# A change to a kernel

A Trainium2 kernel in Tile. Each change is traced through the code before it is run; then its result is given, and at the end why.

## The reference

~~~python
import math
import jax, jax.numpy as jnp
from jax import lax
import numpy as np
D_MODEL = 1024
BATCH = 1
SEQ = 512
DEPTH = 2
N_MIXERS = 2
N_HEADS = 4
QK_DIM = D_MODEL // (2 * N_HEADS)
V_DIM = D_MODEL // N_HEADS
CHUNK = 128
GATE_CAP = 15.0
CONV_WIDTH = 3
D_FF = 4 * D_MODEL
EPS = 1e-6
N_MLSTM_LAYERS = (DEPTH + 1) // 2
N_CONV_LAYERS = DEPTH // 2
QK_COLS = N_HEADS * QK_DIM
MLSTM_IN = 2 * QK_COLS + 2 * D_MODEL + 2 * N_HEADS
CONV_IN = 3 * D_MODEL
kernel_name = "hybrid_mlstm_shortconv_sqrelu"
def rms_norm(x, g):
    xf = x.astype(jnp.float32)
    y = xf * lax.rsqrt(jnp.mean(xf * xf, axis=-1, keepdims=True) + EPS)
    return (y * g.astype(jnp.float32)).astype(x.dtype)
def mlstm_mixer(x, w_in, b_gates, g_hnorm, w_out):
    B_, S, _ = x.shape
    nc = S // CHUNK
    proj = x @ w_in
    q, k, v, o, gates = jnp.split(
        proj, [QK_COLS, 2 * QK_COLS, 2 * QK_COLS + D_MODEL, 2 * QK_COLS + 2 * D_MODEL], axis=-1)
    f32 = jnp.float32
    q = q.astype(f32).reshape(B_, S, N_HEADS, QK_DIM).transpose(0, 2, 1, 3)
    k = (k.astype(f32) * (QK_DIM ** -0.5)).reshape(B_, S, N_HEADS, QK_DIM).transpose(0, 2, 1, 3)
    v = v.astype(f32).reshape(B_, S, N_HEADS, V_DIM).transpose(0, 2, 1, 3)
    gates = gates.astype(f32) + b_gates.astype(f32)
    gates = GATE_CAP * jnp.tanh(gates / GATE_CAP)
    ig = gates[..., :N_HEADS].transpose(0, 2, 1)
    logf = jax.nn.log_sigmoid(gates[..., N_HEADS:]).transpose(0, 2, 1)
    qc = q.reshape(B_, N_HEADS, nc, CHUNK, QK_DIM)
    kc = k.reshape(B_, N_HEADS, nc, CHUNK, QK_DIM)
    vc = v.reshape(B_, N_HEADS, nc, CHUNK, V_DIM)
    igc = ig.reshape(B_, N_HEADS, nc, CHUNK)
    bcum = jnp.cumsum(logf.reshape(B_, N_HEADS, nc, CHUNK), axis=-1)
    b_last = bcum[..., -1]
    log_w = b_last[..., None] - bcum + igc
    m_loc = jnp.max(log_w, axis=-1)
    w = jnp.exp(log_w - m_loc[..., None])
    kv_loc = jnp.einsum('bhcl,bhcld,bhcle->bhcde', w, kc, vc)
    n_loc = jnp.einsum('bhcl,bhcld->bhcd', w, kc)
    def step(carry, inp):
        C, n, m = carry
        bl, ml, kvl, nl = inp
        m_new = jnp.maximum(bl + m, ml)
        a = jnp.exp(bl + m - m_new)
        s = jnp.exp(ml - m_new)
        C_new = a[..., None, None] * C + s[..., None, None] * kvl
        n_new = a[..., None] * n + s[..., None] * nl
        return (C_new, n_new, m_new), (C, n, m)
    init = (jnp.zeros((B_, N_HEADS, QK_DIM, V_DIM), f32),
            jnp.zeros((B_, N_HEADS, QK_DIM), f32),
            jnp.zeros((B_, N_HEADS), f32))
    xs = (jnp.moveaxis(b_last, 2, 0), jnp.moveaxis(m_loc, 2, 0),
          jnp.moveaxis(kv_loc, 2, 0), jnp.moveaxis(n_loc, 2, 0))
    _, (C_prev, n_prev, m_prev) = lax.scan(step, init, xs)
    C_prev = jnp.moveaxis(C_prev, 0, 2)
    n_prev = jnp.moveaxis(n_prev, 0, 2)
    m_prev = jnp.moveaxis(m_prev, 0, 2)
    causal = jnp.tril(jnp.ones((CHUNK, CHUNK), dtype=bool))
    logD = bcum[..., :, None] - bcum[..., None, :] + igc[..., None, :]
    logD = jnp.where(causal, logD, -jnp.inf)
    log_inter = bcum + m_prev[..., None]
    m_t = jnp.maximum(jnp.max(logD, axis=-1), log_inter)
    Dm = jnp.exp(logD - m_t[..., None])
    scores = jnp.einsum('bhcld,bhcsd->bhcls', qc, kc) * Dm
    inter = jnp.exp(log_inter - m_t)
    num = (jnp.einsum('bhcls,bhcse->bhcle', scores, vc)
           + inter[..., None] * jnp.einsum('bhcld,bhcde->bhcle', qc, C_prev))
    den = jnp.sum(scores, axis=-1) + inter * jnp.einsum('bhcld,bhcd->bhcl', qc, n_prev)
    h = num / jnp.maximum(jnp.abs(den), jnp.exp(-m_t))[..., None]
    h = h.reshape(B_, N_HEADS, S, V_DIM).transpose(0, 2, 1, 3)
    h = h * lax.rsqrt(jnp.mean(h * h, axis=-1, keepdims=True) + EPS)
    h = h * g_hnorm.astype(f32).reshape(N_HEADS, V_DIM)
    h = jax.nn.sigmoid(o.astype(f32)) * h.reshape(B_, S, D_MODEL)
    return h.astype(x.dtype) @ w_out
def short_conv_mixer(x, w_in, w_conv, w_out):
    proj = x @ w_in
    bgate, cgate, xh = jnp.split(proj, 3, axis=-1)
    u = cgate * xh
    conv = lax.conv_general_dilated(
        u, w_conv[:, None, :].astype(u.dtype), window_strides=(1,),
        padding=[(CONV_WIDTH - 1, 0)],
        dimension_numbers=('NWC', 'WIO', 'NWC'),
        feature_group_count=D_MODEL)
    return (bgate * conv) @ w_out
def sqrelu_mlp(x, w_up, w_down):
    h = jax.nn.relu(x @ w_up)
    return (h * h) @ w_down
def setup_inputs(seed: int = 0) -> dict:
    key = jax.random.key(seed)
    ks = jax.random.split(key, 12)
    f32 = jnp.float32
    x = jax.random.normal(ks[0], (BATCH, SEQ, D_MODEL), f32)
    norm_g = 1.0 + 0.05 * jax.random.normal(ks[1], (DEPTH, 4, D_MODEL), f32)
    w_in_mlstm = jax.random.normal(ks[2], (N_MLSTM_LAYERS, D_MODEL, MLSTM_IN), f32) * D_MODEL ** -0.5
    i_bias = -3.0 + 0.1 * jax.random.normal(ks[3], (N_MLSTM_LAYERS, N_HEADS), f32)
    f_bias = (jnp.linspace(3.0, 6.0, N_HEADS, dtype=f32)[None, :]
              + 0.1 * jax.random.normal(ks[4], (N_MLSTM_LAYERS, N_HEADS), f32))
    b_gates_mlstm = jnp.concatenate([i_bias, f_bias], axis=-1)
    g_hnorm = 1.0 + 0.05 * jax.random.normal(ks[5], (N_MLSTM_LAYERS, D_MODEL), f32)
    w_out_mlstm = jax.random.normal(ks[6], (N_MLSTM_LAYERS, D_MODEL, D_MODEL), f32) * D_MODEL ** -0.5
    w_in_conv = jax.random.normal(ks[7], (N_CONV_LAYERS, D_MODEL, CONV_IN), f32) * D_MODEL ** -0.5
    w_conv = jax.random.normal(ks[8], (N_CONV_LAYERS, CONV_WIDTH, D_MODEL), f32) * CONV_WIDTH ** -0.5
    w_out_conv = jax.random.normal(ks[9], (N_CONV_LAYERS, D_MODEL, D_MODEL), f32) * D_MODEL ** -0.5
    w_mlp_up = jax.random.normal(ks[10], (DEPTH, D_MODEL, D_FF), f32) * D_MODEL ** -0.5
    w_mlp_down = jax.random.normal(ks[11], (DEPTH, D_FF, D_MODEL), f32) * D_FF ** -0.5
    return {"x": x, "norm_g": norm_g, "w_in_mlstm": w_in_mlstm, "b_gates_mlstm": b_gates_mlstm,
            "g_hnorm": g_hnorm, "w_out_mlstm": w_out_mlstm, "w_in_conv": w_in_conv,
            "w_conv": w_conv, "w_out_conv": w_out_conv, "w_mlp_up": w_mlp_up,
            "w_mlp_down": w_mlp_down}
def reference(x, norm_g, w_in_mlstm, b_gates_mlstm, g_hnorm, w_out_mlstm, w_in_conv,
              w_conv, w_out_conv, w_mlp_up, w_mlp_down):
    for i in range(DEPTH):
        g = norm_g[i]
        j = i // N_MIXERS
        h = rms_norm(x, g[0])
        if i % N_MIXERS == 0:
            h = mlstm_mixer(h, w_in_mlstm[j], b_gates_mlstm[j], g_hnorm[j], w_out_mlstm[j])
        else:
            h = short_conv_mixer(h, w_in_conv[j], w_conv[j], w_out_conv[j])
        x = x + rms_norm(h, g[1])
        h = sqrelu_mlp(rms_norm(x, g[2]), w_mlp_up[i], w_mlp_down[i])
        x = x + rms_norm(h, g[3])
    return x
_drawn_inputs = setup_inputs
def setup_inputs(seed=0):
    import zlib
    import numpy as np
    out = dict(_drawn_inputs(seed))
    spreads = {}
    factors = {}
    for name, (base, spread) in spreads.items():
        noise = np.random.default_rng([zlib.crc32(name.encode()), seed]).standard_normal(out[name].shape)
        drawn = base * np.exp(spread * noise) if base else spread * noise
        out[name] = __import__('jax').numpy.asarray(drawn.astype(out[name].dtype))
    for name, factor in factors.items():
        out[name] = (out[name] * factor).astype(out[name].dtype)
    return out
~~~

## The kernel

This version passes the check below. Parts that the changes do not touch are left out, as marked.

~~~python
from contextlib import ExitStack
import concourse.bass as bass
import concourse.tile as tile
from concourse import mybir
from concourse.masks import make_identity
from concourse._compat import with_exitstack
F32 = mybir.dt.float32
F32R = mybir.dt.float32r
BF16 = mybir.dt.bfloat16
AF = mybir.ActivationFunctionType
ALU = mybir.AluOpType
P = 128
D = 1024
S = 512
NT = S // P
KO = D // P
H = 4
DK = 128
DV = 256
VA = DV + 1
QK = H * DK
FF = 4 * D
G = 4
CAP = 15.0
EPS = 1e-6
NU = 15
NHB = 4
NRAW = 7
NT2 = 8
LATE = 10.4
BLOCK = 5.2
PROD = 2.86
AHEAD = 3
# ... lines 34 to 49 left out
):
    nc = tc.nc
    x2, out2 = x[0], out[0]
    const = ctx.enter_context(tc.tile_pool(name="const", bufs=1))
    big = ctx.enter_context(tc.tile_pool(name="big", bufs=1))
    ps = ctx.enter_context(tc.tile_pool(name="ps", bufs=1, space=bass.MemoryType.PSUM))
    dram = ctx.enter_context(tc.tile_pool(name="dram", bufs=1, space=bass.MemoryType.DRAM))
    def psum(tag, bufs):
        return ps.tile([P, 512], F32, tag=tag, name=tag, bufs=bufs)
    def pu():
        return psum("pu", 4)
    def pd():
        return psum("pd", 2)
    def pt():
        return psum("pt", 2)
    def half_kb(dtype=F32, n=512):
        return big.tile([P, n], dtype, tag="t2", name="t2", bufs=NT2)
    def split(dst_hi, dst_lo, src):
        hi = nc.scalar.copy(dst_hi, src)
        lo = nc.vector.tensor_tensor(
            out=dst_lo, in0=src, in1=dst_hi.bitcast(F32), op=ALU.subtract
        )
        return hi.ins, lo.ins
    def unit(shape, dtype=F32):
        return big.tile([P] + shape, dtype, tag="u", name="u", bufs=NU)
    def pair(dtype=F32R):
        return big.tile([P, 2, 2, 2, 256], dtype, tag="hb", name="hb", bufs=NHB)
    def raw_tile(shape, dtype=F32):
        return big.tile([P] + shape, dtype, tag="raw", name="raw", bufs=NRAW)
    def load(src, a):
        raw = raw_tile([1024])
        nc.sync.dma_start(raw.rearrange("p (a b) -> p a b", a=a), src)
        return raw
    def piece(src, a):
        return halved(load(src, a), a)
    def halved(raw, a):
        w = unit([2, 1024], F32R)
        split(w[:, 0, :], w[:, 1, :], raw)
        return w.rearrange("p s (a b) -> p s a b", a=a)
    def cols_piece(wm, c0):
        return piece(wm[:, c0 : c0 + P].rearrange("(ko p) m -> p ko m", p=P), KO)
    def mm3(o, lhs, rhs, first, last):
        lh, ll = lhs
        rh, rl = rhs
        nc.tensor.matmul(o, lh, rh, start=first, stop=False, skip_group_check=True)
        nc.tensor.matmul(o, lh, rl, start=False, stop=False, skip_group_check=True)
        nc.tensor.matmul(o, ll, rh, start=False, stop=last, skip_group_check=True)
    def rows_of(hT, k, t):
        c = (t % 2) * P
        return [hT[k // 2][:, i, t // 2, k % 2, c : c + P] for i in range(2)]
    def proj_T(o, w, xT, t0, t1):
        for ko in range(KO):
            if ko % 2 == 0:
                step(BLOCK * (t1 - t0) / NT / 4)
            mm3(
                o[:, t0 * P : t1 * P],
                (w[:, 0, ko, :], w[:, 1, ko, :]),
                [xT.f[i][ko // 4][:, ko % 4, t0 * P : t1 * P] for i in range(2)],
                ko == 0,
                ko == KO - 1,
            )
    queue = []
    def put_off(us, fn):
        queue.append([us, fn])
    def step(us):
        for item in queue:
            item[0] -= us
        while queue and queue[0][0] <= 0:
            queue.pop(0)[1]()
    def flush(n=0):
        while len(queue) > n:
            queue.pop(0)[1]()
    ident = const.tile([P, P], F32, name="ident")
    make_identity(nc, ident)
    mhalf = const.tile([P, 2], F32, name="mhalf")
    nc.vector.memset(mhalf, -0.5)
    def gain(i, k):
        g = const.tile([P, D], F32, tag="gain", name="gain", bufs=2)
        nc.gpsimd.dma_start(g, norm_g[i, k].partition_broadcast(P))
        return g
    def small(n=1):
        return const.tile([P, n], F32, tag="small", name="small", bufs=16)
    def rstd_of(ms, n=2):
        r = small()
        nc.vector.scalar_tensor_tensor(
            out=r, in0=ms[:, 0:1], scalar=EPS, in1=ms[:, 1:2], op0=ALU.add, op1=ALU.add
        )
        for i in range(2, n):
            nc.vector.tensor_tensor(out=r, in0=r, in1=ms[:, i : i + 1], op=ALU.add)
        nc.gpsimd.tensor_tensor(out=r, in0=r, in1=mhalf[:, 0:1], op=ALU.pow)
        return r
    def junk(n):
        return big.tile([P, n], BF16, tag="junk", name="junk", bufs=1)
    def part_ms(src, ms, i):
        n = src.shape[-1]
        nc.scalar.activation(
            junk(n), src, AF.Square, scale=float(D) ** -0.5, accum_out=ms[:, i : i + 1]
        )
    class Plain:
        def __init__(self):
            self.f = [[unit([4, S], F32R) for _ in range(2)] for _ in range(2)]
        def take(self, t, q, tp):
            c = slice(t * P, (t + 1) * P)
            return split(
                self.f[0][q][:, :, c], self.f[1][q][:, :, c], tp.rearrange("p (k n) -> p k n", k=4)
            )
    class Seven:
        def __init__(self):
            self.f = {}
            self.keep = [None, None]
            self.first = None
        def part(self, name, c, src):
            if name not in self.f:
                self.f[name] = unit([2, 4, 256], F32R)
            f = self.f[name]
            split(f[:, 0, :, c], f[:, 1, :, c], src)
        def take(self, t, q, tp):
            c = slice((t % 2) * P, (t % 2 + 1) * P)
            a = tp.rearrange("p (k n) -> p k n", k=4)
            if t < 2:
                if t == 0:
                    self.keep[q] = raw_tile([4, 256])
                self.part(("a11", "a12")[q], c, a)
                nc.scalar.copy(self.keep[q][:, :, c], a)
                return
            if q == 0:
                self.first = a
                return
            tt = nc.vector.tensor_tensor
            k0, k1 = (k[:, :, c] for k in self.keep)
            def temp():
                return half_kb().rearrange("p (k n) -> p k n", k=4)
            p1, r3 = temp(), temp()
            self.part("a22", c, a)
            nc.scalar.copy(p1, a)
            tt(out=p1, in0=self.first, in1=p1, op=ALU.subtract)
            tt(out=r3, in0=self.first, in1=k0, op=ALU.subtract)
            self.part("p1", c, p1)
            tt(out=k0, in0=k0, in1=p1, op=ALU.subtract)
            self.part("n2", c, k0)
            self.part("r3", c, r3)
            tt(out=k1, in0=k1, in1=k0, op=ALU.subtract)
            self.part("p4", c, k1)
    def halves(n=2):
        return [slice(i * D // n, (i + 1) * D // n) for i in range(n)]
    def pre_norm(t, xt, g, xT, late):
        ms = small(2)
        for hf, hs in enumerate(halves()):
            part_ms(xt[:, hs], ms, hf)
        r = rstd_of(ms)
        xns = []
        for hs, gh in zip(halves(), g if isinstance(g, list) else [g[:, hs] for hs in halves()]):
            xn = half_kb()
            ins = nc.vector.scalar_tensor_tensor(
# ... lines 204 to 206 left out
        def turn():
            for q, xn in enumerate(xns):
                tp = pt()
                for k in range(4):
                    nc.tensor.transpose(
                        tp[:, k * P : (k + 1) * P], xn[:, k * P : (k + 1) * P], ident
                    )
                last = xT.take(t, q, tp)
            return last
        if late is None:
            return ins.ins, turn
        put_off(late, turn)
    def add_normed(yg, ms, xt, store):
        r = rstd_of(ms, len(yg))
        for hs, y in yg:
            nc.vector.scalar_tensor_tensor(
                out=xt[:, hs], in0=y, scalar=r, in1=xt[:, hs], op0=ALU.mult, op1=ALU.add
            )
            if store is not None:
                nc.sync.dma_start(store[:, hs], xt[:, hs])
    def last_product(wm, r0, hT, g, tail, accs=None, ends=False, ahead=None):
        flush()
        ws = {}
# ... lines 230 to 234 left out
        def ks(o, t, cs, k0, k1):
            hf, c0 = divmod(cs.start, 512)
            n = cs.stop - cs.start
            for k in range(k0, k1):
                w = ws[hf][k // 2]
                mm3(
                    o[:, 0:n],
                    rows_of(hT, k, t),
                    (w[:, 0, k % 2, c0 : c0 + n], w[:, 1, k % 2, c0 : c0 + n]),
                    k == 0,
                    k == KO - 1,
                )
        def done(o, t, cs):
            n = cs.stop - cs.start
            step(BLOCK * n / 512)
            i = len(ygs[t])
            if i == 0:
                mss[t] = small(len(parts[t]))
            yg = half_kb(n=n) if accs is None else accs[t][:, cs]
            ygs[t].append((cs, yg))
            last = i == len(parts[t]) - 1
            o = o[:, 0:n]
            if accs is None:
                part_ms(o, mss[t], i)
                nc.vector.tensor_tensor(out=yg, in0=o, in1=g[:, cs], op=ALU.mult)
            else:
                y = accs[t][:, cs]
                nc.vector.tensor_tensor(out=y, in0=y, in1=o, op=ALU.add)
                part_ms(y, mss[t], i)
                eng = nc.vector if ends and t == NT - 1 else nc.gpsimd
                eng.tensor_tensor(out=yg, in0=y, in1=g[:, cs], op=ALU.mult)
            if last:
                tail(t, ygs[t], mss[t])
        for hf in range(2):
            ws[hf] = [
                piece(
                    wm[r0 + 2 * i * P : r0 + 2 * (i + 1) * P, halves()[hf]].rearrange(
                        "(k p) m -> p k m", p=P
                    ),
# ... lines 274 to 276 left out
            ]
            os = [pd() for _ in range(2)]
            first = KO - 2 if hf == 0 else 0
            for t in range(2):
                ks(os[t], t, parts[t][hf], 0, first)
            for t in range(2):
                ks(os[t], t, parts[t][hf], first, KO)
                done(os[t], t, parts[t][hf])
        for t in range(2, NT):
            if ahead is not None:
                ahead()
            for cs in parts[t]:
                o = pd()
                ks(o, t, cs, 0, KO)
                done(o, t, cs)
    wi = w_in_mlstm[0]
    xT = Plain()
    def token_tiles():
        ts = [unit([2, D]) for _ in range(NT // 2)]
        return [ts[t // 2][:, t % 2, :] for t in range(NT)]
    xs = token_tiles()
    def load_x(t):
        nc.sync.dma_start(xs[t], x2[t * P : (t + 1) * P, :])
    v = [None] * NT
    def v_src(hf, i):
        c0 = 2 * QK + hf * 512
        return wi[2 * i * P : 2 * (i + 1) * P, c0 : c0 + 512].rearrange("(k p) m -> p k m", p=P)
    def v_half(hf, ws, before, after):
        for t in range(NT):
            before(t)
            o = pu()
            for ko in range(KO):
                if ko % 2 == 0:
                    step(BLOCK / 4)
                mm3(
                    o,
                    [xT.f[i][ko // 4][:, ko % 4, t * P : (t + 1) * P] for i in range(2)],
                    (ws[ko // 2][:, 0, ko % 2, :], ws[ko // 2][:, 1, ko % 2, :]),
                    ko == 0,
                    ko == KO - 1,
                )
            if hf == 0:
                if t % 2 == 0:
                    v[t : t + 2] = [unit([2, H, VA])] * 2
                v[t] = v[t][:, t % 2]
                nc.gpsimd.memset(v[t][:, :, DV : DV + 1], 1.0)
            nc.scalar.copy(
                v[t][:, 2 * hf : 2 * hf + 2, 0:DV], o.rearrange("p (h e) -> p h e", h=2)
            )
            after(t)
    grow = const.tile([1, D], F32, tag="gain", name="grow", bufs=2)
    nc.sync.dma_start(grow, norm_g[0, 0].rearrange("(one n) -> one n", one=1))
    for hs in halves():
        nc.sync.dma_start(xs[0][:, hs], x2[0:P, hs])
    raws = [load(v_src(0, i), 2) for i in range(2)]
    load_x(1)
    raws += [load(v_src(0, i), 2) for i in range(2, 4)]
    ones = const.tile([1, P], F32, name="ones")
    nc.vector.memset(ones, 1.0)
    g0 = const.tile([P, D], F32, tag="gain", name="gain", bufs=2)
    gps = [pu() for _ in range(2)]
    for hs, o in zip(halves(), gps):
        nc.tensor.matmul(o, ones, grow[:, hs], start=True, stop=True)
    normed, turn = pre_norm(0, xs[0], gps, xT, None)
    with tc.issue_after(normed):
        ws = [halved(raws[0], 2)]
    hi, lo = turn()
    def next_x(t):
        if t + 1 < NT:
            if t > 0:
                load_x(t + 1)
            pre_norm(t + 1, xs[t + 1], g0, xT, 2.6)
    with tc.issue_after(hi), tc.issue_after(lo):
        ws.append(halved(raws[1], 2))
        for hs, o in zip(halves(), gps):
            nc.scalar.copy(g0[:, hs], o)
        next_x(0)
        ws += [halved(raw, 2) for raw in raws[2:]]
    v_half(0, ws, lambda t: next_x(t) if t > 0 else None, lambda t: None)
    graw = raw_tile([KO, 2 * H])
    later = tc.keep_in_program_order
    later(
        nc.sync.dma_start(
            graw,
            wi[:, 2 * QK + 2 * D : 2 * QK + 2 * D + 2 * H].rearrange("(ko p) m -> p ko m", p=P),
        )
    )
    gw = raw_tile([KO, P], F32R)
    nc.gpsimd.memset(gw.bitcast(F32), 0.0)
    for e in range(2):
        split(
# ... lines 368 to 371 left out
    bg = const.tile([P, 1], F32, name="bg")
    nc.gpsimd.memset(bg, 0.0)
    bcol = b_gates[0].rearrange("(n one) -> n one", one=1)
    later(nc.sync.dma_start(bg[0:H, :], bcol[0:H]))
    later(nc.sync.dma_start(bg[32 : 32 + H, :], bcol[H : 2 * H]))
    bgc = const.tile([P, 1], F32, name="bgc")
    later(
        nc.vector.tensor_scalar(out=bgc, in0=bg, scalar1=1.0 / CAP, scalar2=None, op0=ALU.mult)
    )
# ... lines 381 to 384 left out
    for ko in range(KO):
        for part in range(2):
            nc.tensor.matmul(
                gp,
                gw[:, ko, :],
                xT.f[part][ko // 4][:, ko % 4, :],
                start=ko == 0 and part == 0,
                stop=ko == KO - 1 and part == 1,
            )
    def take_qk(i, o):
        h = i // 2
        if i % 2 == 0:
            if h % 2 == 0:
                qk[h : h + 2] = [pair(F32).rearrange("p a b c n -> p a (b c n)")] * 2
            qk[h] = qk[h][:, h % 2, :].rearrange("p (a n) -> p a n", a=2)
            nc.scalar.mul(qk[h][:, 1, :], o, float(DK) ** -0.5)
            kT[h] = qk[h][:, 1, :]
        else:
            nc.vector.tensor_copy(qk[h][:, 0, :], o)
            qT[h] = qk[h][:, 0, :]
    qkw = []
    def qk_blocks(i0, i1):
        for i in range(i0, i1):
            while len(qkw) < min(2 * H, i + 3):
                h, q = len(qkw) // 2, len(qkw) % 2
                qkw.append(cols_piece(wi, (0 if q else QK) + h * DK))
            o = pu()
            proj_T(o, qkw[i], xT, 0, NT)
            take_qk(i, o)
# ... lines 414 to 416 left out
    def rows():
        i = row_i[0]
        row_i[0] += 1
        return row_tiles[i // 4][0:H, i % 4, :]
    GR = 32 + H
# ... lines 422 to 444 left out
    M = rows()
    mprev = const.tile([H, NT + 1], F32, name="mprev")
# ... lines 447 to 456 left out
    def by_chunk(r):
        return r.rearrange("h (c l) -> h c l", l=P)
# ... lines 459 to 477 left out
    acol = const.tile([P, NT, H], F32, name="acol")
    nc.scalar.copy(acol, cp4[:, :, 0, 0:H])
    ecol = const.tile([P, NT, 3, H], F32, name="ecol")
# ... lines 481 to 486 left out
    dec = const.tile([P, NT, H], F32, name="dec")
    nc.vector.tensor_copy(dec.rearrange("p c h -> p (c h)"), dps[:, 0 : NT * H])
    M2 = big.tile([P, S], F32R, tag="t2", name="M2", bufs=NT2)[0:GR, :]
    nc.gpsimd.memset(M2.bitcast(F32), 0.0)
    split(M2[0:H, :], M2[32:GR, :], M)
    sel = big.tile([P, H, P], F32R, tag="t2", name="sel", bufs=NT2)[0:GR, :, :]
# ... lines 493 to 499 left out
    DT = pair(F32).rearrange("p a b c (d l) -> p (a b) (c d) l", l=P)
# ... lines 501 to 526 left out
    C = [None] * H
    Cs = unit([2, H, VA])
    def chunk_of(ts, c):
        if c % 2 == 0:
            ts[c : c + 2] = [raw_tile([2, S])] * 2
        ts[c] = ts[c][:, c % 2, :]
        return ts[c].rearrange("p (h l) -> p h l", h=H)
    def scores(c):
        cs = slice(c * P, (c + 1) * P)
        sp = pd()
        for h in range(H):
            nc.tensor.matmul(
                sp[:, h * P : (h + 1) * P], kT[h][:, cs], qT[h][:, cs], start=True, stop=True
            )
        nc.vector.tensor_tensor(
            out=chunk_of(Pm, c),
            in0=sp.rearrange("p (h l) -> p h l", h=H),
            in1=DT[:, :, c, :],
            op=ALU.mult,
        )
        if c < NT - 1:
            kp = pd()
            for h in range(H):
                nc.tensor.transpose(kp[:, h * P : (h + 1) * P], kT[h][:, cs], ident)
            nc.vector.tensor_tensor(
                out=chunk_of(kw, c),
                in0=kp.rearrange("p (h l) -> p h l", h=H),
                in1=ecol[:, c, 2, :].unsqueeze(2).broadcast_to([P, H, P]),
                op=ALU.mult,
            )
    def core(c, hf):
# ... lines 558 to 562 left out
        for h in range(2 * hf, 2 * hf + 2):
            ip = pt()
            nc.tensor.matmul(
                ip[:, 0:VA], Pm[c][:, h * P : (h + 1) * P], v[c][:, h, :], start=True, stop=True
            )
            if c == 0:
                nc.scalar.copy(comb[c][:, h, :], ip[:, 0:VA])
            else:
                ep = pd()
                nc.tensor.matmul(ep[:, 0:VA], qT[h][:, cs], C[h], start=True, stop=True)
                nc.scalar.mul(comb[c][:, h, :], ep[:, 0:VA], ecol[:, c, 0, h : h + 1])
                nc.vector.tensor_tensor(
                    out=comb[c][:, h, :], in0=comb[c][:, h, :], in1=ip[:, 0:VA], op=ALU.add
                )
            if c < NT - 1:
                vp = pd()
                nc.tensor.matmul(
                    vp[:, 0:VA], kw[c][:, h * P : (h + 1) * P], v[c][:, h, :], start=True, stop=True
                )
                Cn = Cs[:, c % 2, h, :]
                if c == 0:
                    nc.vector.tensor_copy(Cn, vp[:, 0:VA])
                else:
                    nc.vector.scalar_tensor_tensor(
                        out=Cn,
# ... lines 588 to 590 left out
                        op0=ALU.mult,
                        op1=ALU.add,
                    )
                C[h] = Cn
# ... lines 595 to 610 left out
        nc.vector.tensor_tensor(out=f, in0=f, in1=ms, op=ALU.mult)
        nc.vector.tensor_scalar(out=f, in0=f, scalar1=EPS, scalar2=None, op0=ALU.add)
        nc.gpsimd.tensor_tensor(out=f, in0=f, in1=mhalf, op=ALU.pow)
        nc.vector.tensor_tensor(out=f, in0=f, in1=r, op=ALU.mult)
        for i in range(2):
# ... lines 616 to 619 left out
    vrow = half_kb(n=P)[0:32, :]
    nc.sync.dma_start(vrow[0:24, :], w_conv[0].rearrange("k (j p) -> (k j) p", p=P))
    nc.sync.dma_start(vrow[24:32, :], g_hnorm[0].rearrange("(j p) -> j p", p=P))
    vps = pt()
    nc.tensor.transpose(vps[:, 0:32], vrow, ident[0:32, 0:32])
    vcol = const.tile([P, 32], F32, name="vcol")
    nc.vector.tensor_copy(vcol, vps[:, 0:32])
    hT = [None] * (KO // 2)
    def put_pair(ts, j, src):
        if j % 2 == 0:
            ts[j // 2] = pair()
        f = ts[j // 2]
        split(f[:, 0, :, j % 2, :], f[:, 1, :, j % 2, :], src.rearrange("p (a n) -> p a n", a=2))
    def take_o(j, o, late):
        sg = half_kb()
        nc.scalar.activation(sg, o, AF.Sigmoid)
        put_off(late, lambda: gated(j, sg))
    def gated(j, sg):
        h, e0 = j // 2, (j % 2) * P
        tp = pt()
        for c in range(NT):
            nc.tensor.transpose(tp[:, c * P : (c + 1) * P], comb[c][:, h, e0 : e0 + P], ident)
        pr = half_kb()
        nc.vector.scalar_tensor_tensor(
            out=pr, in0=tp, scalar=vcol[:, 24 + j : 25 + j], in1=sg, op0=ALU.mult, op1=ALU.mult
        )
        put_pair(hT, j, pr)
    def scores_and_core(t):
        scores(t)
        if t > 0:
            core(t - 1, 0)
    v_half(1, [piece(v_src(1, i), 2) for i in range(4)], lambda t: None, scores_and_core)
    for j in range(KO):
        w = cols_piece(wi, 2 * QK + D + j * P)
        o = pu()
        proj_T(o, w, xT, 0, NT)
        take_o(j, o, BLOCK if j < KO - 1 else 0)
        if j <= NT:
            core((j - 1) % NT, 0 if j == 0 else 1)
    xs = token_tiles()
    xd = [dram.tile([P, D], F32, name=f"xd{t}") for t in range(NT)]
    def fetch_x():
        xs[:] = token_tiles()
        for t in range(NT):
            nc.gpsimd.dma_start(xs[t], xd[t])
    def tail_to(gn, nxt):
        def tail(t, yg, ms2):
            if nxt is None:
                add_normed(yg, ms2, xs[t], out2[t * P : (t + 1) * P, :])
            else:
                add_normed(yg, ms2, xs[t], None)
                pre_norm(t, xs[t], gn, nxt, LATE)
                nc.gpsimd.dma_start(xd[t], xs[t])
        return tail
    for t in range(NT):
        load_x(t)
    xT2 = Seven()
    def prod(o, fw, fx, first):
        for p in range(4):
            step(PROD / 4)
            for u in range(2):
                mm3(
                    o[:, u * 256 : (u + 1) * 256],
                    [fw[:, i, p, u * P : (u + 1) * P] for i in range(2)],
                    [fx[:, i, p, :] for i in range(2)],
                    first and p == 0 and u == 0,
                    p == 3,
                )
    class Quad:
        def __init__(self, wm, c0, c1, xT, take, claim=lambda: None):
            self.wm, self.cols, self.xT, self.take = wm, (c0, c1), xT, take
            self.claim = claim
        def block(self, kh, nh):
            c = self.cols[nh]
            raw = raw_tile([4, 256])
            nc.sync.dma_start(
                raw,
                self.wm[kh * 512 : (kh + 1) * 512, c : c + 256].rearrange("(p q) m -> q p m", q=P),
            )
            return raw
        def factor(self, src):
            w = unit([2, 4, 256], F32R)
            split(w[:, 0], w[:, 1], src)
            return w
        def values(self):
            return by_tile(half_kb())
        def prepare(self):
            self.f1 = self.factor(self.block(0, 0))
        def prepare_more(self):
            self.f2 = self.factor(self.block(1, 0))
        def begin(self, bank):
            self.x, self.y = bank(), pu()
            prod(self.x, self.f1, self.xT.f["a11"], True)
            nc.scalar.mul(by_tile(self.y), by_tile(self.x), -1.0)
        def second(self):
            prod(self.x, self.f2, self.xT.f["a12"], False)
        def put_by(self):
            self.v = self.values()
            nc.scalar.copy(self.v, by_tile(self.x))
        def sums(self):
            tt = nc.vector.tensor_tensor
            a, b = self.block(0, 0), self.block(0, 1)
            tt(out=a, in0=a, in1=b, op=ALU.add)
            d = self.block(1, 1)
            t2 = raw_tile([4, 256])
            tt(out=t2, in0=a, in1=d, op=ALU.add)
            tt(out=b, in0=b, in1=d, op=ALU.add)
            c = self.block(1, 0)
            tt(out=c, in0=c, in1=t2, op=ALU.add)
            self.ts = c, a, t2, b, d
        def run_first(self):
            tt = nc.vector.tensor_tensor
            f = self.xT.f
            self.claim()
            o, z, y = pd(), pd(), self.y
            f4, f5, f6, f7, f3 = (self.factor(t) for t in self.ts)
            prod(o, f4, f["a22"], True)
            prod(z, f5, f["p1"], True)
            s5 = self.values()
            nc.scalar.copy(s5, by_tile(z))
            prod(y, f6, f["n2"], False)
            s2 = self.values()
            nc.scalar.copy(s2, by_tile(y))
            prod(z, f3, f["p4"], False)
            prod(y, f7, f["r3"], False)
            tt(out=s2, in0=by_tile(z), in1=s2, op=ALU.add)
            self.take(1, 0, s2, None)
            s3 = self.values()
            nc.scalar.mul(s3, by_tile(y), -1.0)
            tt(out=s5, in0=by_tile(y), in1=s5, op=ALU.add)
            self.take(1, 1, s5, None)
            self.take(0, 0, self.v, None)
            tt(out=s3, in0=by_tile(o), in1=s3, op=ALU.add)
            self.take(0, 1, s3, None)
        def run(self, begun):
            tt = nc.vector.tensor_tensor
            f = self.xT.f
            bank = pd if begun else pu
            self.claim()
            a, b = self.block(0, 0), self.block(0, 1)
            if not begun:
                self.f1 = self.factor(a)
                self.begin(pu)
            y = self.y
            tt(out=a, in0=a, in1=b, op=ALU.add)
            f5 = self.factor(a)
            z = bank()
            if not begun:
                prod(z, f5, f["p1"], True)
            d = self.block(1, 1)
            tt(out=a, in0=a, in1=d, op=ALU.add)
            f6 = self.factor(a)
            prod(y, f6, f["n2"], False)
            s5, s2 = self.values(), self.values()
            if begun:
                nc.scalar.copy(s2, by_tile(y))
                prod(z, f5, f["p1"], True)
            nc.scalar.copy(s5, by_tile(z))
            if not begun:
                nc.scalar.copy(s2, by_tile(y))
            c = self.block(1, 0)
            if not begun:
                self.f2 = self.factor(c)
                self.second()
                self.take(0, 0, self.values(), by_tile(self.x))
            tt(out=b, in0=b, in1=d, op=ALU.add)
            prod(y, self.factor(b), f["r3"], False)
            o = bank()
            nc.scalar.mul(by_tile(o), by_tile(y), -1.0)
            prod(z, self.factor(d), f["p4"], False)
            tt(out=s5, in0=by_tile(y), in1=s5, op=ALU.add)
            self.take(1, 1, s5, None)
            tt(out=s2, in0=by_tile(z), in1=s2, op=ALU.add)
            self.take(1, 0, s2, None)
            if begun:
                self.take(0, 0, self.v, None)
            tt(out=a, in0=a, in1=c, op=ALU.add)
            prod(o, self.factor(a), f["a22"], False)
            self.take(0, 1, self.values(), by_tile(o))
    def enter(quads):
        for qd in quads:
            qd.prepare()
        yield
        for qd in quads:
            qd.prepare_more()
        quads[0].sums()
        yield
        flush(2)
        for qd, bank in zip(quads, (pd, pd, pu)):
            qd.begin(bank)
        for qd in quads:
            qd.second()
            qd.put_by()
        flush()
    def by_tile(o):
        return o.rearrange("p (u n) -> p u n", u=2)
    def mlp(i, xT, gain_of, tail_of, ends=False, ahead=None):
        NG = FF // P // G
        hs = [None] * (FF // P // 2)
        def quad(g):
            def take(nh, half, c, o):
                j = 2 * g + nh
                if o is not None:
                    nc.scalar.activation(c, o, AF.Relu)
                else:
                    o = c
                nc.vector.scalar_tensor_tensor(
                    out=c, in0=o, scalar=0.0, in1=c, op0=ALU.max, op1=ALU.mult
                )
                if hs[j] is None:
                    hs[j] = pair()
                split(hs[j][:, 0, half], hs[j][:, 1, half], c)
            return Quad(w_up[i], g * 512, g * 512 + 256, xT, take)
        ys = []
        def down(g):
            if g == 0:
                ys.extend(token_tiles())
            for hf, cs in enumerate(halves()):
                ws = [
                    piece(
                        w_dn[i][r * P : (r + 2) * P, cs].rearrange("(k p) m -> p k m", p=P), 2
                    )
                    for r in (g * G, g * G + 2)
                ]
                for t in range(NT):
                    o = pd()
                    for k in range(G):
                        w = ws[k // 2]
                        mm3(
                            o,
                            rows_of(hs, g * G + k, t),
                            (w[:, 0, k % 2, :], w[:, 1, k % 2, :]),
                            k == 0,
                            k == G - 1,
                        )
                    yh = ys[t][:, cs]
                    if g == 0:
                        nc.scalar.copy(yh, o)
                    else:
                        nc.vector.tensor_tensor(out=yh, in0=yh, in1=o, op=ALU.add)
        quads = [quad(g) for g in range(NG)]
        yield from enter(quads[:AHEAD])
        gy, tail = gain_of(), tail_of()
        quads[0].run_first()
        quads[1].run(True)
        for g in range(NG - 2):
            down(g)
            quads[g + 2].run(g + 2 < AHEAD)
            if g == NG - 4:
                fetch_x()
        last_product(w_dn[i], FF - D, hs[-(KO // 2) :], gy, tail, ys, ends, ahead)
    def conv(xT, gain_of, tail_of, ahead):
        wm = w_in_conv[0]
        yT = [None] * (KO // 2)
        ys = {}
        tt = nc.vector.tensor_tensor
        def gated(p):
            u = raw_tile([2, S])
            uh = u.rearrange("p u (h n) -> p h u n", h=2)
            got = {}
            def claim():
                if p % 2 == 0:
                    ys[0] = unit([4, S])
                    nc.gpsimd.memset(ys[0][:, 0, 0:1], 0.0)
                nc.gpsimd.memset(u[:, 0, 0:1], 0.0)
            def take(nh, half, v, o):
                if (nh, half) == (0, 0) and o is not None:
                    nc.scalar.copy(v, o)
                    o = None
                got[nh, half] = v if o is None else o
                if (0, half) in got and (1, half) in got:
                    tt(out=uh[:, half], in0=got[0, half], in1=got[1, half], op=ALU.mult)
                if len(got) < 4:
                    return
                for i in range(2):
                    j = 2 * p + i
                    y = ys[0][:, j % 4, :]
                    nc.scalar.mul(y, u[:, i, :], vcol[:, 16 + j : 17 + j])
                    for k in (1, 0):
                        n = 2 - k
                        nc.vector.scalar_tensor_tensor(
                            out=y[:, n:],
                            in0=u[:, i, : S - n],
                            scalar=vcol[:, 8 * k + j : 8 * k + j + 1],
                            in1=y[:, n:],
                            op0=ALU.mult,
                            op1=ALU.add,
                        )
            return Quad(wm, D + p * 256, 2 * D + p * 256, xT, take, claim)
        def out_gate(b):
            def take(nh, half, v, o):
                j = 2 * b + nh
                y = ys[0].rearrange("p u (h n) -> p h u n", h=2)[:, half, 2 * nh : 2 * nh + 2, :]
                tt(out=v, in0=v if o is None else o, in1=y, op=ALU.mult)
                if yT[j] is None:
                    yT[j] = pair()
                split(yT[j][:, 0, half], yT[j][:, 1, half], v)
            return Quad(wm, b * 512, b * 512 + 256, xT, take)
        quads = [gated(0), gated(1), gated(2), out_gate(0), gated(3), out_gate(1)]
        first = quads[:AHEAD]
        yield from enter(first)
        quads[0].run_first()
        for i in (1, 3, 2, 4, 5):
            quads[i].run(quads[i] in first)
            if i == 2:
                fetch_x()
        last_product(w_out_conv[0], 0, yT, gain_of(), tail_of(), ahead=ahead)
    xT3, xT4 = Seven(), Seven()
    m0 = mlp(
        0, xT2, lambda: gain(0, 3), lambda: tail_to(gain(1, 0), xT3), ahead=lambda: next(sc)
    )
    sc = conv(xT3, lambda: gain(1, 1), lambda: tail_to(gain(1, 2), xT4), lambda: next(m1))
    m1 = mlp(1, xT4, lambda: gain(1, 3), lambda: tail_to(None, None), ends=True)
    last_product(
        w_out_mlstm[0], 0, hT, gain(0, 1), tail_to(gain(0, 2), xT2), ahead=lambda: next(m0)
    )
    for m in (m0, sc, m1):
        for _ in m:
            pass
_INS = [
    "x", "norm_g", "w_in_mlstm", "b_gates_mlstm", "g_hnorm", "w_out_mlstm", "w_in_conv",
    "w_conv", "w_out_conv", "w_mlp_up", "w_mlp_down",
]
_OUTS = [((1, 512, 1024), "float32")]
def kernel(**inputs):
    import numpy as _np
    import concourse.bacc as _bacc
    import concourse.tile as _tile
    from concourse import mybir as _mybir
    from concourse.bass_utils import run_bass_kernel_spmd as _run
    nc = _bacc.Bacc("TRN2", target_bir_lowering=False, num_devices=1)
    arrays, args = {}, []
    for name in _INS:
        a = _np.ascontiguousarray(inputs[name])
        arrays[f"in_{name}_dram"] = a
        args.append(nc.dram_tensor(f"in_{name}_dram", a.shape, _mybir.dt.from_np(a.dtype), kind="ExternalInput").ap())
    for i, (shape, dtype) in enumerate(_OUTS):
        dt = _mybir.dt.from_np(_np.dtype(dtype))
        args.append(nc.dram_tensor(f"out_{i}_dram", shape, dt, kind="ExternalOutput").ap())
    with _tile.TileContext(nc) as tc:
        tile_hybrid_trunk(tc, *args)
    r = _run(nc, [arrays], core_ids=[0])
    got = tuple(r.results[0][f"out_{i}_dram"] for i in range(len(_OUTS)))
    return got[0]
~~~

## The check

Each version is built for the chip and then run in the instruction-level simulator with its race detector on. The run must end, and the outputs must be finite and agree with the reference within bounds. A version can fail by a data race, a semaphore race, a deadlock, NaN or inf, wrong values, a read of memory that it has not written, or a refusal by the build. The simulator fills memory that was never written with NaN and refuses most reads of bytes that still belong to an earlier tile. Tile gives a tile its slot at its first write; tiles of one tag take their slots in the order in which the code first writes them, while other ready work may be reordered; a deadlock over slots is found when the kernel is built.

## Change 1, to the kernel above

~~~diff
--- before.py
+++ after.py
@@ -289,6 +289,27 @@
                 o = pd()
                 ks(o, t, cs, 0, KO)
                 done(o, t, cs)
+    class Sums:
+        def __init__(self, wm, c0, c1):
+            def src(kh, c):
+                return wm[kh * 512 : (kh + 1) * 512, c : c + 256].rearrange("(p q) m -> q p m", q=P)
+            self.a, self.b, self.c, self.d = src(0, c0), src(0, c1), src(1, c0), src(1, c1)
+            self.f = [
+                dram.tile([P, 4, 256], F32, name=f"f{n}_{len(made)}") for n in (5, 6, 7, 3)
+            ]
+        def stage(self, i):
+            f5, f6, f7, f3 = self.f
+            if i == 0:
+                for f, blk in zip(self.f, (self.a, self.d, self.b, self.c)):
+                    nc.sync.dma_start(f, blk)
+                return
+            for f, blk in (((f5, self.b), (f7, self.d)), ((f6, f5),), ((f3, f6),))[i - 1]:
+                nc.gpsimd.dma_start(f, blk, accum_op=ALU.add, max_dma_last_dim=D)
+    made = {}
+    def sums_of(key, wm, cols):
+        for c in cols:
+            made[key, c[0]] = Sums(wm, *c)
+        return [made[key, c[0]] for c in cols]
     wi = w_in_mlstm[0]
     xT = Plain()
     def token_tiles():
@@ -644,7 +665,23 @@
             out=pr, in0=tp, scalar=vcol[:, 24 + j : 25 + j], in1=sg, op0=ALU.mult, op1=ALU.mult
         )
         put_pair(hT, j, pr)
+    def up_cols(gs):
+        return [(g * 512, g * 512 + 256) for g in gs]
+    early = sums_of(0, w_up[0], up_cols(range(AHEAD)))
+    later = sums_of(
+        "conv",
+        w_in_conv[0],
+        [(D + p * 256, 2 * D + p * 256) for p in range(3)]
+        + up_cols([0])
+        + [(D + 768, 2 * D + 768)]
+        + up_cols([1]),
+    ) + sums_of(1, w_up[1], up_cols(range(AHEAD)))
+    def all_of(sums, i):
+        for sm in sums:
+            sm.stage(i)
     def scores_and_core(t):
+        if t != 2:
+            all_of(early, min(t, 2))
         scores(t)
         if t > 0:
             core(t - 1, 0)
@@ -654,6 +691,8 @@
         o = pu()
         proj_T(o, w, xT, 0, NT)
         take_o(j, o, BLOCK if j < KO - 1 else 0)
+        if j == 3:
+            all_of(early, 3)
         if j <= NT:
             core((j - 1) % NT, 0 if j == 0 else 1)
     xs = token_tiles()
@@ -686,9 +725,10 @@
                     p == 3,
                 )
     class Quad:
-        def __init__(self, wm, c0, c1, xT, take, claim=lambda: None):
+        def __init__(self, wm, c0, c1, xT, take, key, claim=lambda: None):
             self.wm, self.cols, self.xT, self.take = wm, (c0, c1), xT, take
             self.claim = claim
+            self.pre = made.get((key, c0))
         def block(self, kh, nh):
             c = self.cols[nh]
             raw = raw_tile([4, 256])
@@ -716,23 +756,17 @@
         def put_by(self):
             self.v = self.values()
             nc.scalar.copy(self.v, by_tile(self.x))
-        def sums(self):
-            tt = nc.vector.tensor_tensor
-            a, b = self.block(0, 0), self.block(0, 1)
-            tt(out=a, in0=a, in1=b, op=ALU.add)
-            d = self.block(1, 1)
-            t2 = raw_tile([4, 256])
-            tt(out=t2, in0=a, in1=d, op=ALU.add)
-            tt(out=b, in0=b, in1=d, op=ALU.add)
-            c = self.block(1, 0)
-            tt(out=c, in0=c, in1=t2, op=ALU.add)
-            self.ts = c, a, t2, b, d
+        def summed(self, i):
+            raw = raw_tile([4, 256])
+            nc.sync.dma_start(raw, self.pre.f[i])
+            return self.factor(raw)
         def run_first(self):
             tt = nc.vector.tensor_tensor
             f = self.xT.f
             self.claim()
             o, z, y = pd(), pd(), self.y
-            f4, f5, f6, f7, f3 = (self.factor(t) for t in self.ts)
+            f4, f5, f6, f7 = (self.summed(i) for i in (3, 0, 1, 2))
+            f3 = self.factor(self.block(1, 1))
             prod(o, f4, f["a22"], True)
             prod(z, f5, f["p1"], True)
             s5 = self.values()
@@ -755,20 +789,24 @@
             tt = nc.vector.tensor_tensor
             f = self.xT.f
             bank = pd if begun else pu
+            pre = self.pre is not None
             self.claim()
-            a, b = self.block(0, 0), self.block(0, 1)
+            if not pre:
+                a, b = self.block(0, 0), self.block(0, 1)
             if not begun:
-                self.f1 = self.factor(a)
+                self.f1 = self.factor(self.block(0, 0) if pre else a)
                 self.begin(pu)
             y = self.y
-            tt(out=a, in0=a, in1=b, op=ALU.add)
-            f5 = self.factor(a)
+            if not pre:
+                tt(out=a, in0=a, in1=b, op=ALU.add)
+            f5 = self.summed(0) if pre else self.factor(a)
             z = bank()
             if not begun:
                 prod(z, f5, f["p1"], True)
-            d = self.block(1, 1)
-            tt(out=a, in0=a, in1=d, op=ALU.add)
-            f6 = self.factor(a)
+            if not pre:
+                d = self.block(1, 1)
+                tt(out=a, in0=a, in1=d, op=ALU.add)
+            f6 = self.summed(1) if pre else self.factor(a)
             prod(y, f6, f["n2"], False)
             s5, s2 = self.values(), self.values()
             if begun:
@@ -777,24 +815,27 @@
             nc.scalar.copy(s5, by_tile(z))
             if not begun:
                 nc.scalar.copy(s2, by_tile(y))
-            c = self.block(1, 0)
+            if not pre or not begun:
+                c = self.block(1, 0)
             if not begun:
                 self.f2 = self.factor(c)
                 self.second()
                 self.take(0, 0, self.values(), by_tile(self.x))
-            tt(out=b, in0=b, in1=d, op=ALU.add)
-            prod(y, self.factor(b), f["r3"], False)
+            if not pre:
+                tt(out=b, in0=b, in1=d, op=ALU.add)
+            prod(y, self.summed(2) if pre else self.factor(b), f["r3"], False)
             o = bank()
             nc.scalar.mul(by_tile(o), by_tile(y), -1.0)
-            prod(z, self.factor(d), f["p4"], False)
+            prod(z, self.factor(self.block(1, 1) if pre else d), f["p4"], False)
             tt(out=s5, in0=by_tile(y), in1=s5, op=ALU.add)
             self.take(1, 1, s5, None)
             tt(out=s2, in0=by_tile(z), in1=s2, op=ALU.add)
             self.take(1, 0, s2, None)
             if begun:
                 self.take(0, 0, self.v, None)
-            tt(out=a, in0=a, in1=c, op=ALU.add)
-            prod(o, self.factor(a), f["a22"], False)
+            if not pre:
+                tt(out=a, in0=a, in1=c, op=ALU.add)
+            prod(o, self.summed(3) if pre else self.factor(a), f["a22"], False)
             self.take(0, 1, self.values(), by_tile(o))
     def enter(quads):
         for qd in quads:
@@ -802,7 +843,6 @@
         yield
         for qd in quads:
             qd.prepare_more()
-        quads[0].sums()
         yield
         flush(2)
         for qd, bank in zip(quads, (pd, pd, pu)):
@@ -829,7 +869,7 @@
                 if hs[j] is None:
                     hs[j] = pair()
                 split(hs[j][:, 0, half], hs[j][:, 1, half], c)
-            return Quad(w_up[i], g * 512, g * 512 + 256, xT, take)
+            return Quad(w_up[i], g * 512, g * 512 + 256, xT, take, i)
         ys = []
         def down(g):
             if g == 0:
@@ -863,6 +903,10 @@
         quads[0].run_first()
         quads[1].run(True)
         for g in range(NG - 2):
+            if i == 0:
+                for k in range(3):
+                    if 0 <= g - k < 4:
+                        all_of(later[3 * k : 3 * k + 3], g - k)
             down(g)
             quads[g + 2].run(g + 2 < AHEAD)
             if g == NG - 4:
@@ -905,7 +949,7 @@
                             op0=ALU.mult,
                             op1=ALU.add,
                         )
-            return Quad(wm, D + p * 256, 2 * D + p * 256, xT, take, claim)
+            return Quad(wm, D + p * 256, 2 * D + p * 256, xT, take, "conv", claim)
         def out_gate(b):
             def take(nh, half, v, o):
                 j = 2 * b + nh
@@ -914,7 +958,7 @@
                 if yT[j] is None:
                     yT[j] = pair()
                 split(yT[j][:, 0, half], yT[j][:, 1, half], v)
-            return Quad(wm, b * 512, b * 512 + 256, xT, take)
+            return Quad(wm, b * 512, b * 512 + 256, xT, take, "conv")
         quads = [gated(0), gated(1), gated(2), out_gate(0), gated(3), out_gate(1)]
         first = quads[:AHEAD]
         yield from enter(first)
~~~

### Trace

1. The diff, hunk by hunk.
- `Sums`, `made`, `sums_of`: four `dram.tile([P, 4, 256])` per quad in pool `dram` (bufs=1). `stage(0)` issues four HBM-to-DRAM copies on `nc.sync`. Stages 1 to 3 issue accumulating DMAs on `nc.gpsimd`.
- `early` (3 Sums, key 0), `later` (6 with key "conv", 3 with key 1), `all_of`; `scores_and_core` stages `early`.
- o-gate loop: `all_of(early, 3)` at j == 3.
- `Quad.__init__`: `self.pre = made.get((key, c0))`.
- `sums` is removed; `summed(i)` loads `pre.f[i]` into tag `raw` and splits it into tag `u`; `run_first` uses it.
- `run`: a `pre` branch replaces the VectorE adds.
- `enter`: drops `quads[0].sums()`.
- `mlp`, `conv`: keys are passed; `later` is staged in the g loop when i == 0.

2. Do the DRAM sums equal the old ones? The old `sums` gave `ts = c, a, t2, b, d` with a = a+b, t2 = a+b+d, b = b+d, c = a+b+c+d, unpacked as `f4, f5, f6, f7, f3`.
Stage 0 zips `(f5, f6, f7, f3)` with `(a, d, b, c)`. Stage 1 gives f5 = a+b and f7 = b+d. Stage 2 gives f6 = d+f5 = a+b+d. Stage 3 gives f[3] = c+f6 = a+b+c+d.
`src(kh, c)` has the slice and rearrange of `block(kh, nh)`: a = (0,0), b = (0,1), c = (1,0), d = (1,1). The values agree up to the order of fp32 additions.

3. `run_first`: `(3, 0, 1, 2)` maps f4 = f[3], f5 = f[0], f6 = f[1], f7 = f[2]; `f3 = factor(block(1, 1))` = d. All five match step 2.
`run` with pre: p1 takes `summed(0)` = a+b, n2 takes `summed(1)` = a+b+d, r3 takes `summed(2)` = b+d, p4 takes `block(1, 1)`, a22 takes `summed(3)`. The old branch had the same five factors. With pre and not begun, `f1` uses `block(0, 0)` and `c` is loaded by `if not pre or not begun`. With pre and begun, `c` is never named afterwards. No matmul, flag or PSUM call moves.

4. Keys. Key 0: c0 = 0, 512, 1024 for g = 0..2, and `quad(g)` looks up `(i, g * 512)`; g = 3..7 find None and take the old path. Key "conv": c0 = 1024, 1280, 1536, 0, 1792, 512, all distinct. `gated(p)` asks D + 256p = 1024, 1280, 1536, 1792; `out_gate(b)` asks 0, 512. The c1 values 2D + 256p and b*512 + 256 match the Quad arguments. The three `run_first` quads, (0,0), ("conv",1024), (1,0), all have a `pre`. `made` is filled before `quad` is first called at `next(m0)`.

5. Do DRAM tiles share a slot? The name is `f"f{n}_{len(made)}"`, evaluated before `made[key, c[0]]` is assigned, so the suffix runs 0..11. Since `later` is built from distinct keys, 48 names are distinct, in the manner of `xd{t}`. Each is 128 × 1024 × 4 B = 512 KiB, 24 MiB in all, against 24 GiB of HBM per core pair.

6. Is the rebinding of `later` harmful? It held `tc.keep_in_program_order`; the printed calls (`graw`, `bg`, `bgc`) run before the new assignment. Parts of `core` and the gate code are left out. No printed function that runs afterwards calls `later(...)`.

7. Stages of `early`. `after(t)` runs for t = 0..3: t = 0 gives stage 0, t = 1 stage 1, t = 2 nothing, t = 3 `min(3, 2)` = stage 2. Stage 3 follows at j == 3. Each stage is issued once and in order. The first read, `summed(3)` in m0's `run_first`, is traced after the first `last_product`.

8. Stages of `later`. NG = 32 // 4 = 8, so g = 0..5. Group k gets stage g − k while 0 ≤ g − k < 4: k = 0 at g = 0..3, k = 1 at g = 1..4, k = 2 at g = 2..5. The last trip, g = 5, issues stage 3 of group 2. All nine Sums receive four stages, none twice, because of `if i == 0`. `next(sc)` comes in m0's closing `last_product`, and `enter` reads only `block`. The first `summed` of conv is after the loop.

9. Are the chained DMAs ordered? The Trainium skill, DMA: Bandwidth & Descriptors, states that two DMAs on one queue are not ordered, and that an accumulate loses a write landing between its read and write; the later one must wait on the earlier one's semaphore. The chains are: f5 copy, f5 += b, read by f6 += f5; f6 copy, f6 += f5, read by f3 += f6; f3 copy, f3 += f6; f7 copy, f7 += d; then `summed`. Every destination and intermediate source is a tile from `dram.tile(...)`, so Tile records the write-after-write and read-after-write edges from the tile's access history and emits the waits. The two accumulates of stage 1 hit f5 and f7, different tiles. The other sources are input weights that nothing writes.

10. Are the operands legal? The same page puts accumulation on the GpSimd queue only; the line is `nc.gpsimd.dma_start(..., accum_op=ALU.add, ...)`. Dtypes are fp32 on both sides, so nothing casts, and each destination element is named once. Stage 1 moves 512 runs of 256 elements, 32 per engine. Stages 2 and 3 are contiguous rows, capped by `max_dma_last_dim=D` at 1024 elements, below the 2048 that page gives for the inline adder. The Trainium skill does not say how that keyword lowers; the printed lines break no stated limit.

11. Can slots deadlock? Tag `raw` (7): the old `sums` held five raws across a yield; now each `summed` raw is freed by its `split`. Tag `u` (15): `run_first` still takes five factors before its first `prod`, and `run` takes each factor at the same program point. Pressure is equal or lower. The new DMAs need no SBUF slot.

12. Queue neighbours. A `summed` load on `nc.sync` waits for an accumulate, which by its data waits only for earlier-traced DMAs. On GpSimd the neighbours are the `v` memset, the `pow` of `rstd_of`, `gain`, the `xd` stores and `fetch_x` at g == 4; a wait there delays them but by its data depends on nothing traced later. The removed adds carried load-to-add-to-split edges; load-to-split remains through the `raw` tile.

13. Weighing. Values, keys, stage coverage and slots all close on printed lines. The riskiest new access is `f6 += f5` and `f3 += f6`, DRAM-to-DRAM accumulates behind other DMAs; it is closed by `dram.tile([P, 4, 256], ...)`, which puts them under Tile's dependency tracking. The residual risk is a build refusal of the accumulating form. The version is expected to pass.

Verdict before the run: it passes the check (chance of passing: 77 in 100).

### Result

The version passed the check. It also gave the right result on a Trainium2 chip.

## Why change 1 passed

A near version gave wrong values:

~~~text
output 0 (1, 512, 1024): relative error 6.402e-01 (under 2e-2 is asked for); farthest at (0, 77, 877): -2.5187323093414307 for 6.113796234130859
~~~

From that version to this one:

~~~diff
--- before.py
+++ after.py
@@ -766,6 +766,7 @@
             self.claim()
             o, z, y = pd(), pd(), self.y
-            prod(o, self.factor(self.block(1, 1)), f["a22"], True)
-            f5, f6, f7, f3 = (self.summed(i) for i in range(4))
+            f4, f5, f6, f7 = (self.summed(i) for i in (3, 0, 1, 2))
+            f3 = self.factor(self.block(1, 1))
+            prod(o, f4, f["a22"], True)
             prod(z, f5, f["p1"], True)
             s5 = self.values()
~~~

The weak place is the pairing of the DRAM sums with the `Seven` parts in `run_first`. `stage` leaves `self.f` = (a+b, a+b+d, b+d, a+b+c+d), and d alone comes from `block(1, 1)`. The removed `sums` handed over `c, a, t2, b, d` as `f4, f5, f6, f7, f3`, so the four-block sum meets `f["a22"]` and d meets `f["p4"]`. The rule comes from the code: `run` pairs them the same way. The lines `self.summed(i) for i in (3, 0, 1, 2)` and `f3 = self.factor(self.block(1, 1))` keep it. The trap is the naming: `Sums` calls its last tile `f3`, while `f3` in `run_first` is d.

The near version followed the name: `range(4)` put a+b+c+d on `f["p4"]` and `block(1, 1)` on `f["a22"]`. Banks `o` and `z` were both wrong, hence `take(0, 1, ...)` and `take(1, 0, ...)`, in all three `run_first` quads: both MLPs and the conv. All bytes were written and ordered, so the error was finite: relative error 6.402e-01 against 2e-2. The message names no line; in the diff only this swap changes values.

The second risk, the chained accumulates, is closed by `dram.tile`: the Trainium skill, DMA: Bandwidth & Descriptors, requires a completion wait between dependent DMAs, and Tile emits it. The race detector was silent and the chip run was right.

The trace in hindsight. Step 12's list of GpSimd neighbours is off: the list leaves out the `pow` in `core`, the `nc.gpsimd` multiply in `done` and the memsets in the conv's `claim`; its conclusion stands, since by their data the accumulates wait only for earlier-traced DMAs. Steps 2 and 3 decided it: they mapped `(3, 0, 1, 2)` and `block(1, 1)` onto the old `ts` order, exactly the lines that the near version had swapped. The counts hold on recount: 48 tiles, 24 MiB, g = 0..5, 32 runs per engine. Step 6 rested on left-out lines of `core`, step 11 on a slot comparison without a full count, and step 10 on an undocumented `max_dma_last_dim`. The result settles all three: no late call of `later`, no slot deadlock, no refusal of the DRAM-to-DRAM accumulate. It also bears out step 9, that Tile orders DMAs on DRAM tiles.

To carry over. When precomputed operand sums move into an indexed list, write out what each index holds and match it to the partner of each `prod` call in the old code, since a name such as `f3` can mean different sums in two scopes. For chained accumulating DMAs, check that each destination is a tracked tile.
